# A change to a kernel

A Trainium2 kernel in raw Bass. Each change is traced through the code before it is run; then its result is given, and at the end why.

## The inputs

From the reference program:

~~~python
D_MODEL = 1024
BATCH = 1
SEQ = 512
DEPTH = 1
HEAD_DIM = 128
HEADS_PER_GROUP = 4
DILATION_GROUPS = ((128, 1), (512, 4), (2048, 16))
N_GROUPS = 3
ATT_WIDTH = HEADS_PER_GROUP * HEAD_DIM
QKV_WIDTH = N_GROUPS * ATT_WIDTH
BAND_BLOCK = 128
LRU_WIDTH = D_MODEL
LRU_BLOCKS = 16
LRU_BLOCK_DIM = LRU_WIDTH // LRU_BLOCKS
CONV_WIDTH = 4
LRU_C = 8.0
N_BRANCHES = 2
NORM_EPS = 1e-6
NEG_INF = -1e30
SPLIT_SIZES = (QKV_WIDTH, QKV_WIDTH, QKV_WIDTH, ATT_WIDTH, LRU_WIDTH, LRU_WIDTH, N_BRANCHES * D_MODEL)
IN_WIDTH = 3 * QKV_WIDTH + ATT_WIDTH + 2 * LRU_WIDTH + N_BRANCHES * D_MODEL
DEPTH_2 = 2
HEAD_DIM_2 = 64
GM_GROUPS = 4
GM_CHUNK = 128
GM_WIDTH = GM_GROUPS * HEAD_DIM_2
DA_HEADS = 4
DA_QK_DIM = HEAD_DIM_2 // 2
DA_V_DIM = HEAD_DIM_2
DA_QK_WIDTH = DA_HEADS * 2 * DA_QK_DIM
DA_WIDTH = DA_HEADS * DA_V_DIM
NSA_HEADS = 8
NSA_KV_GROUPS = 2
NSA_WIDTH = NSA_HEADS * HEAD_DIM_2
NSA_KV_WIDTH = NSA_KV_GROUPS * HEAD_DIM_2
CMP_LEN = 32
CMP_STRIDE = 16
SLC_LEN = 64
def setup_inputs(seed=0):
    out = dict(first_inputs(seed))
    for name, value in second_inputs(seed + 1).items():
        if name != "x":
            out[name + "_2"] = value
    return out
def setup_inputs(seed=0):
    import zlib
    import numpy as np
    out = dict(_drawn_inputs(seed))
    spreads = {}
    factors = {'b_mod': 4.075,
     'g_pre': 3.17,
     'conv_b': 6.705,
     'b_rg': 64.0,
     'b_ig': 52.069,
     'g_post': 3.913,
     'gm_ln_g_2': 8.0,
     'gm_b_s_2': 2.962,
     'da_lambda_2': 8.0,
     'da_sub_g_2': 6.299,
     'nsa_cmp_pe_2': 48.731}
    for name, (base, spread) in spreads.items():
        noise = np.random.default_rng([zlib.crc32(name.encode()), seed]).standard_normal(out[name].shape)
        drawn = base * np.exp(spread * noise) if base else spread * noise
        out[name] = __import__('jax').numpy.asarray(drawn.astype(out[name].dtype))
    for name, factor in factors.items():
        out[name] = (out[name] * factor).astype(out[name].dtype)
    return out
~~~

## The kernel

This version passes the check below. Parts that the changes do not touch are left out, as marked.

~~~python
import math
import numpy as np
import concourse.bass as bass
from concourse import mybir
F32 = mybir.dt.float32
F32R = mybir.dt.float32r
ALU = mybir.AluOpType
ACT = mybir.ActivationFunctionType
AX = mybir.AxisListType.X
NEG = -1.0e30
BIG = 3.0e38
EPS = 1e-6
S = 512
# ... lines 14 to 16 left out
def host_constants():
# ... lines 18 to 21 left out
    c["ones"] = np.ones((128, 128), np.float32)
# ... lines 23 to 65 left out
RES = ["ident", "ones", "bones", "tril", "C", "R64", "ca", "any", "quad"]
# ... lines 67 to 72 left out
    def up(self, key, by=1):
        self.n += by
        self.new[key] = self.n
        return self.sem, by
# ... lines 77 to 84 left out
    def up(self, key, lets=None):
        if lets is not None:
            self.let[lets] = (self.name, key)
        return super().up(key)
    def wait_ge(self, sig, key):
        v = sig.value(key)
        if v > self.seen.get(sig.name, 0):
            self.e.wait_ge(sig.sem, v)
            self.seen[sig.name] = v
class Banks:
    def __init__(self, tiles, old):
        self.t, self.turn, self.held, self.at, self.let = tiles, {}, [None] * 8, {}, old.get("let", {})
    def take(self, key, ring):
        n = self.turn.get(ring, 0)
        self.turn[ring] = n + 1
        i = ring[n % len(ring)]
        before, self.held[i], self.at[key] = self.held[i], key, i
        return self.t[i], self.let.get(before)
    def of(self, key):
        return self.t[self.at[key]]
# ... lines 105 to 213 left out
M_DENSE, M_ROPE, M_SC, M_TR, M_OD, M_HB = (0, 1), (2,), (3, 4), (5,), (6,), (7,)
N_SC, N_TR, N_OC, N_AUX = (2, 3), (4, 5), (6, 7), (7,)
M_FIRST = (0, 1, 3, 4)
O1_ROWS, O2_ROWS = (2, 3, 4, 0), (1, 5, 6, 7)
def build(nc, A, out, old):
# ... lines 219 to 233 left out
    ps = Banks([nc.alloc_psum_tensor(f"bank{i}", [128, 512], F32) for i in range(8)], old)
# ... lines 235 to 246 left out
    ident, ones = cst["ident"], cst["ones"]
    tmp = [sb(f"tmp{i}", 512) for i in range(5)]
# ... lines 249 to 292 left out
    gmb, wsT = here("gmb", 256), here("wsT", 512)
# ... lines 294 to 335 left out
    place_of, prior, holder = {index["wo", 2]: 3, index["wo", 3]: 4}, {}, [None] * 5
# ... lines 337 to 342 left out
        prior[i] = [h for h in reversed(holder[place_of[i]] or [])]
# ... lines 344 to 391 left out
    def act_w(name, ahead=1, last=1):
        for i, h in due("act", name, ahead, last):
# ... lines 394 to 405 left out
            nc.scalar.activation(o, r, ACT.Copy).then_inc(*w_hi.up((i, h)))
# ... lines 407 to 429 left out
    def bank(key, ring):
        t, let = ps.take(key, ring)
        if let is not None:
            pe.wait_ge(engines[let[0]], let[1])
        return t
# ... lines 435 to 468 left out
    def turn(o, i):
        n = i.shape[0]
        return nc.tensor.transpose(o, i, ident[0:n, 0:n])
# ... lines 472 to 510 left out
    def pe_ada(n, ring):
# ... lines 512 to 514 left out
        for i in range(0, wd, 128):
            m = turn(t[:, i:i + 128], ada_acc(n)[:, i:i + 128])
# ... lines 517 to 540 left out
    def pe_sums(st, hv):
        t = bank(("nrm", st, hv), F_AUX)
        pe.wait_ge(dve, ("na", st, 6, hv))
        nc.tensor.matmul(t[:, COLS[hv]], ones, nacc[:, COLS[hv]], start=True, stop=False)
        pe.wait_ge(act, ("sq", st, 7, hv))
        nc.tensor.matmul(t[:, COLS[hv]], ones, sq7[:, COLS[hv]], start=False, stop=True).then_inc(*pe.up(("nrm", st, hv)))
# ... lines 547 to 551 left out
    def act_rstd(st, hv, key, lets, rstd=rstd):
# ... lines 553 to 590 left out
    def act_split(key, c, src, by):
        act.wait_ge(dve, by)
        nc.scalar.activation(a_hi[:, c, :], src, ACT.Copy).then_inc(*act.up(("ah",) + key))
# ... lines 594 to 671 left out
    def pe_vectors(g):
# ... lines 673 to 675 left out
        turn(t[:, 0:n], vs[g][0:n, 0:128]).then_inc(*pe.up(("vec", g)))
# ... lines 677 to 680 left out
    def pe_start():
        pe.wait_ge(ld_res[0], 0)
        for tb in range(4):
            for hf in range(2):
                t = bank(("xt", tb, hf), B_DENSE)
                pe.wait_ge(ld_x[tb], 0)
                for c in range(4):
                    m = turn(t[:, c * 128:c * 128 + 128], xs[tb][:, (hf * 4 + c) * 128:(hf * 4 + c) * 128 + 128])
# ... lines 689 to 691 left out
    def pe_rstd():
        t = bank(("nrm", "b1"), (7,))
        pe.wait_ge(dve, "diag")
        nc.tensor.matmul(t[:, :], ones, nacc[:, :], start=True, stop=True).then_inc(*pe.up(("nrm", "b1")))
# ... lines 696 to 702 left out
    def pe_presum(q):
        pe.wait_ge(dve, ("msum", q))
        nc.tensor.matmul(ps.of(("mt", q))[:, :], ones, msum[q][:, :], start=False, stop=True).then_inc(*pe.up(("mt", q)))
    def pe_norm(st, hv, cs):
        t = bank(("nrm", st, hv), F_AUX) if cs[0] == 0 else ps.of(("nrm", st, hv))
        for c in cs:
            pe.wait_ge(act, ("sqp", st, hv, c))
            nc.tensor.matmul(t[:, COLS[hv]], ones, tmp[c % 4][:, COLS[hv]], start=c == 0, stop=c == NK - 1).then_inc(
# ... lines 711 to 746 left out
    def act_chunk(q):
        for c in (2 * q, 2 * q + 1):
# ... lines 749 to 755 left out
            nc.scalar.activation(h_hi[:, c, :], tmp[c % 4][:, :], ACT.Copy).then_inc(*act.up(("hh", "b1", c)))
# ... lines 757 to 832 left out
    def pool_start():
# ... lines 834 to 839 left out
        for k in range(min(PRESUM), NK):
            v.tensor_scalar(cb[k][:, :], ones, csil[:, k:k + 1], None, ALU.mult).then_inc(
# ... lines 842 to 877 left out
    def act_u(c):
        act.wait_ge(pe, ("U", c))
        act.wait_ge(dve, ("conv", c - 2) if c >= 2 else ("pad", c))
        nc.scalar.activation(upad[c % 2][:, 3:515], ps.of(("U", c))[:, :], ACT.Copy).then_inc(
# ... lines 882 to 1146 left out
    def pe_att(j):
# ... lines 1148 to 1171 left out
        before = None
        for b, n0, n1 in ATT_PARTS:
            t = bank(("at", j, b, n0), A_TR)
            pe.wait_ge(act, ("ae", j, b))
            for i, (_, _, off) in enumerate(blocks(b)[n0:n1]):
                m = turn(t[:, i * 128:i * 128 + 128], Es[b % 2][:, off:off + 128])
# ... lines 1178 to 1193 left out
        for b in range(4):
            m = turn(t[:, b * 128:b * 128 + 128], ot[j % 2][:, b * 128:b * 128 + 128])
# ... lines 1196 to 1199 left out
    def copy_part(e, j, b, n0, n1):
# ... lines 1201 to 1207 left out
        if e is act:
            nc.scalar.activation(tmp[n % 3][:, 0:w], src, ACT.Copy).then_inc(
# ... lines 1210 to 1249 left out
    def act_att(j):
# ... lines 1251 to 1255 left out
        def scaled(b):
# ... lines 1257 to 1261 left out
            nc.scalar.activation(ot[j % 2][:, b * 128:b * 128 + 128], ps.of(("ob", j))[:, b * 128:b * 128 + 128], ACT.Copy,
# ... lines 1263 to 1267 left out
        before = None
# ... lines 1269 to 1319 left out
    def act_attention():
        att = None
        for s, name, j, done in att_sequence():
# ... lines 1323 to 1325 left out
            for m in range(4 if name[0] == "pa" else 2):
# ... lines 1327 to 1331 left out
                if name[0] == "qk" and m == 0:
# ... lines 1333 to 1338 left out
                    nc.scalar.activation(qk2[jh % 2][0][:, g * 512:g * 512 + 512], ps.of(key)[:, :], ACT.Copy).then_inc(
                        *act.up(("q", jh, g), lets=key))
                elif name[0] == "v" and m == 1:
                    act.wait_ge(pe, key)
                    nc.scalar.activation(vg[:, name[2], 2:4, :], ps.of(key)[:, :].rearrange("p (t n) -> p t n", t=2),
                                         ACT.Copy).then_inc(*act.up(name + (1,), lets=key))
# ... lines 1345 to 1432 left out
    def act_wo(c, hv):
# ... lines 1434 to 1438 left out
        nc.scalar.activation(outin[:, c, cols], ps.of(("wo", c, hv))[:, cols], ACT.Copy, scale=gp[:, c:c + 1]).then_inc(
# ... lines 1440 to 1444 left out
    def act_out():
        for c in range(NK):
# ... lines 1447 to 1449 left out
            nc.scalar.activation(h_hi[:, c, :], outin[:, c, :], ACT.Copy).then_inc(*act.up(("hh", "wo", 0, c)))
# ... lines 1451 to 1693 left out
    ld_ws, ld_bs = sig("ws_in"), sig("bs_in")
# ... lines 1695 to 1715 left out
    def act_rope(l, key, p):
# ... lines 1717 to 1719 left out
        nc.scalar.activation(pair(p)[0][:, :], ps.of(key)[:, :], ACT.Copy).then_inc(*act.up(("rq", l, p), lets=key))
# ... lines 1721 to 1740 left out
    def pe_da(l):
        od = [None]
        def step(s):
            if s < 16:
                c, b, par = DA_ITEMS[s]
                w = (b + 1) * 128
                for m in range(2):
                    t = bank(("ds", l, s, m), M_SC)
# ... lines 1749 to 1769 left out
            if 0 <= n < 16:
# ... lines 1771 to 1773 left out
                for i in range(b + 1):
                    m = turn(t[:, i * 128:i * 128 + 128], E5[2 * n % 7][:, i * 128:i * 128 + 128])
                m.then_inc(*pe.up(("dt", l, n)))
            if s in (12, 20):
                c = s // 20
                t = bank(("db", l, c), M_SC[1:] if c else M_ROPE)
# ... lines 1780 to 1787 left out
    def da_copy(e, l, n):
# ... lines 1789 to 1795 left out
        if e is act:
            nc.scalar.activation(pt, src, ACT.Copy).then_inc(*act.up(("dp", l, n), lets=("dt", l, n)))
# ... lines 1798 to 1841 left out
    def act_da(l):
        def first_map(n):
# ... lines 1844 to 1847 left out
            nc.scalar.activation(E0, E0, ACT.Copy, scale=sts[n][:, 2:3]).then_inc(*act.up(("dk", l, n)))
        for s in range(22):
# ... lines 1850 to 1862 left out
            if s in (11, 19):
# ... lines 1864 to 1866 left out
                nc.scalar.activation(o, ps.of(("od", l, c))[:, :], ACT.Copy).then_inc(*act.up(("do", l, c), lets=("od", l, c)))
# ... lines 1868 to 1915 left out
    def act_hidden(l, m):
        t = ps.of(("hb", l, m))
        act.wait_ge(pe, ("hb", l, m))
        nc.scalar.activation(hsum[0:64, :], t[64:128, 0:256], ACT.Copy).then_inc(*act.up(("h1", l, m)))
    def act_hidden_silu(l, m):
        z = gmb[0:64, 0:256]
# ... lines 1922 to 1924 left out
        nc.scalar.activation(z, z, use(ACT.Ln), bias=ones[0:64, 0:1]).then_inc(*act.up(("h4", l, m)))
        act.wait_ge(act, PREV)
        nc.scalar.activation(z, z, use(ACT.Exp), scale=-1.0).then_inc(*act.up(("hs", l, m)))
    def dve_hidden_silu(l, m):
        z = gmb[0:64, 0:256]
# ... lines 1930 to 1935 left out
    def pe_hidden_turn(l, m):
        t = bank(("ht", l, m), N_TR if m else M_ROPE)
        pe.wait_ge(dve, ("h5", l, m))
        for hc in range(2):
            i = turn(t[:, hc * 64:hc * 64 + 64], gmb[0:64, hc * 128:hc * 128 + 128])
        i.then_inc(*pe.up(("ht", l, m)))
    def act_hidden_turn(l, m):
        act.wait_ge(pe, ("ht", l, m))
        nc.scalar.activation(hid[m][:, :], ps.of(("ht", l, m))[:, 0:128], ACT.Copy).then_inc(
# ... lines 1945 to 1954 left out
    def act_kc(l):
        act.wait_ge(pe, ("hk", l))
        nc.scalar.activation(lamt[:, 0:64], ps.of(("hk", l))[:, 0:64], ACT.Copy).then_inc(*act.up(("ka", l), lets=("hk", l)))
# ... lines 1958 to 1996 left out
    def pe_gates(l):
        t = bank(("gt", l), M_ROPE)
        pe.wait_ge(act, ("ng", l))
        for tb in range(4):
            m = turn(t[:, tb * 128:tb * 128 + 128], pair(10)[0][:, tb * 128:tb * 128 + 128])
        m.then_inc(*pe.up(("gt", l)))
    def pe_cs(l, b):
        t = bank(("cs", l, b), (M_SC[0:1], M_TR, N_AUX, N_AUX)[b])
# ... lines 2005 to 2010 left out
    def dve_cm(l, b):
        e3 = EC[:, 0:256].rearrange("p (h c) -> p h c", h=8)
        lC = stl[b % 2][:, 0:8]
        ca = cst["ca"][:, b * 32:b * 32 + 32].unsqueeze(1).to_broadcast((128, 8, 32))
        dve.wait_ge(pe, ("ct", l, b - 1) if b else ("dt", l, 13))
# ... lines 2016 to 2018 left out
        dve.wait_ge(dve, PREV)
        nc.vector.tensor_reduce(lC, e3, AX, ALU.max).then_inc(*dve.up(("cx", l, b)))
        dve.wait_ge(dve, PREV)
        nc.vector.tensor_tensor(e3, e3, lC.unsqueeze(2).to_broadcast((128, 8, 32)), ALU.subtract).then_inc(
            *dve.up(("cd", l, b)))
    def act_ce(l, b):
        act.wait_ge(dve, ("cd", l, b))
        nc.scalar.activation(EC[:, 0:256], EC[:, 0:256], use(ACT.Exp), scale=0.125).then_inc(*act.up(("ce", l, b)))
    def dve_cn(l, b):
        e3 = EC[:, 0:256].rearrange("p (h c) -> p h c", h=8)
        g4 = gates[:, :].rearrange("p (t h r) -> p t h r", t=4, r=3)
        lC = stl[b % 2][:, 0:8]
        dve.wait_ge(act, ("ce", l, b))
        nc.vector.tensor_reduce(lC, e3, AX, ALU.add).then_inc(*dve.up(("cl", l, b)))
        dve.wait_ge(dve, PREV)
        nc.vector.reciprocal(lC, lC).then_inc(*dve.up(("cr", l, b)))
        dve.wait_ge(dve, PREV)
        nc.vector.scalar_tensor_tensor(lC, lC, cst["any"][:, b:b + 1], g4[:, b, :, 0], ALU.mult, ALU.mult).then_inc(
            *dve.up(("cg", l, b)))
        dve.wait_ge(dve, PREV)
        nc.vector.tensor_tensor(e3, e3, lC.unsqueeze(2).to_broadcast((128, 8, 32)), ALU.mult).then_inc(
            *dve.up(("cn", l, b)))
    def act_pc(l, b):
        act.wait_ge(pe, ("ct", l, b))
        if b == 0:
            act.wait_ge(dve, ("rd", l, 9))
            act.wait_ge(dve, ("kc", l, 1))
        nc.scalar.activation(pcT[:, :].rearrange("p (g s) -> p g s", g=2)[:, :, b * 128:b * 128 + 128],
                             ps.of(("ct", l, b))[:, 0:256].rearrange("p (g s) -> p g s", g=2), ACT.Copy).then_inc(
                                 *act.up(("pc", l, b), lets=("ct", l, b)))
    def nsa_E(s, par):
        return (E5[0:6] + exs)[2 * (s % 4) + par]
    def nsa_P(s, par):
        return tmp[3 + 2 * (s % 2) + par]
    EC = E5[6]
    def pe_nsa(l):
        oc = {}
        def compressed(c, start):
            g = c // 2
            pe.wait_ge(dve, ("vb", l))
            pe.wait_ge(act, ("pc", l, 3))
            return nc.tensor.matmul(oc[c][:, :], VB[:, c * 128:c * 128 + 128], pcT[:, g * 512:g * 512 + 512],
                                    start=start, stop=True, skip_group_check=not start)
        def scores(s):
            c, b, br = NSA_ITEMS[s]
            w, g = (b + 1) * 128, c // 2
            pe.wait_ge(dve, ("rd", l, 9))
            pe.wait_ge(cross_in[br], l)
            t = [bank(("ns", l, s, par), N_SC) for par in range(2)]
            for par in range(2):
                r = slice(par * 64, par * 64 + 64)
                k0 = (g ^ par) * 512
                nc.tensor.matmul(t[par][:, 0:w], nq[r, c * 512 + b * 128:c * 512 + b * 128 + 128],
                                 (ks, kw)[br][r, k0:k0 + w], start=True, stop=True).then_inc(
                                     *pe.up(("ns", l, s, par)))
        def turns(n):
            b = NSA_ITEMS[n][1]
            for par in range(2):
                t = bank(("nt", l, n, par), N_TR)
                pe.wait_ge(dve, ("nn", l, n, par))
                for i in range(b + 1):
                    m = turn(t[:, i * 128:i * 128 + 128], nsa_E(n, par)[:, i * 128:i * 128 + 128])
                m.then_inc(*pe.up(("nt", l, n, par)))
        def values(n):
            c, b, br = NSA_ITEMS[n]
            g = c // 2
            if n % 8 == 0:
                oc[c] = bank(("oc", l, c), N_OC[c % 2:c % 2 + 1])
                if c:
                    compressed(c, True)
                else:
                    nc.tensor.matmul(oc[c][:, :], cst["C"][:, 0:128], cst["C"], start=True, stop=True)
            for par in range(2):
                pe.wait_ge(*nsa_copier(l, n, par))
            pe.wait_ge(dve, ("vsw", l, 0))
            pe.wait_ge(act, ("vsw", l, 1))
            for i in range(b + 1):
                v = vsw[:, i * 256 + br * 128 + g * 64:i * 256 + br * 128 + g * 64 + 64]
                for par in range(2):
                    m = nc.tensor.matmul(oc[c][par * 64:par * 64 + 64, b * 128:b * 128 + 128], v,
# ... lines 2099 to 2120 stand in the diff
                pe_cs(l, (s + 2) // 2)
            if s == 5:
                t = bank(("wt", l), N_TR)
                pe.wait_ge(pool, ("tril", l, 3))
# ... lines 2125 to 2137 stand in the diff
                c = s // 16
                bo = bank(("bo", l, c), N_OC[0:1])
                pe.wait_ge(act, ("wt", l))
                for tb in range(4):
                    tb2, i = tb // 2, tb % 2
                    pe.wait_ge(dve, ("gm", l, tb2))
                    for g in (2 * c, 2 * c + 1):
                        m = nc.tensor.matmul(bo[g % 2 * 64:g % 2 * 64 + 64, tb * 128:tb * 128 + 128],
                                             tmp[1 + tb2][:, i * 256 + g * 64:i * 256 + g * 64 + 64],
                                             wsT[:, g * 128:g * 128 + 128], start=True, stop=True)
                m.then_inc(*pe.up(("bo", l, c)))
            yield
    def nsa_copier(l, n, par):
        return (act if par else dve), ("np", l, n, par)
    def nsa_copy(e, l, n):
        if not 0 <= n < 32:
            return
        par = 1 if e is act else 0
        w = (NSA_ITEMS[n][1] + 1) * 128
        e.wait_ge(pe, ("nt", l, n, par))
        if n >= 2:
            e.wait_ge(pe, ("nv", l, n - 2))
        src, pt = ps.of(("nt", l, n, par))[:, 0:w], nsa_P(n, par)[:, 0:w]
        if e is act:
            act.wait_ge(dve, ("rd", l, 9))
            nc.scalar.activation(pt, src, ACT.Copy).then_inc(*act.up(("np", l, n, par), lets=("nt", l, n, par)))
        else:
            nc.vector.tensor_copy(pt, src).then_inc(*dve.up(("np", l, n, par), lets=("nt", l, n, par)))
    def oc_done(l, c):
        return ("oc", l, 0) if c == 0 else ("nv", l, 8 * c + 7)
    OC_STEP = (12, 20, 28, 35)
    def dve_nsa(l):
        def smallest(s):
            c, b, br = NSA_ITEMS[s]
            w = (b + 1) * 128
            for par in range(2):
                st = sts[2 * (s % 8) + par]
                if s >= 4:
                    dve.wait_ge(pe, ("nt", l, s - 4, par))
                dve.wait_ge(pe, ("ns", l, s, par))
                nc.vector.tensor_tensor_reduce(nsa_E(s, par)[:, 0:w], ps.of(("ns", l, s, par))[:, 0:w],
                                               cst["C"][:, 512 - w:512], -NSC, BIG, ALU.add, ALU.min,
                                               st[:, 0:1]).then_inc(*dve.up(("nm", l, s, par), lets=("ns", l, s, par)))
        def norm(n):
            c, b, br = NSA_ITEMS[n]
            w = (b + 1) * 128
            both = small[:, 384 + 8 * (n % 8):392 + 8 * (n % 8)].rearrange("p (a f) -> p a f", a=2)
            dve.wait_ge(act, ("ne", l, n, 1))
            nc.vector.reciprocal(both[:, :, 2:3], both[:, :, 1:2]).then_inc(*dve.up(("nr", l, n)))
            for par in range(2):
                st, q = sts[2 * (n % 8) + par], b * 24 + (2 * c + par) * 3 + 1 + br
                E = nsa_E(n, par)[:, 0:w]
                dve.wait_ge(dve, ("nr", l, n))
# ... lines 2191 to 2199 stand in the diff
                c = s // 16
                dve.wait_ge(pe, ("bo", l, c))
                dve.wait_ge(act, ("gmb", l))
                nc.vector.scalar_tensor_tensor(
                    tmp[c][:, :].rearrange("p (n t) -> p n t", n=4),
                    ps.of(("bo", l, c))[:, :].rearrange("p (n t) -> p n t", n=4), V(f"ln_g{l}", c, 1),
                    gmb[:, c * 128:c * 128 + 128].unsqueeze(1).to_broadcast((128, 4, 128)), ALU.mult,
                    ALU.add).then_inc(*dve.up(("g7", l, c), lets=("bo", l, c)))
            if s in (14, 17):
                c = s // 17
                dve.wait_ge(act, ("gu", l, c))
                dve.wait_ge(dve, PREV)
                nc.vector.tensor_tensor(tmp[c][:, :], tmp[c][:, :], gmu[:, c * 512:c * 512 + 512], ALU.mult).then_inc(
                    *dve.up(("g8", l, c)))
            if s == 0:
                dve_hidden(l, 1)
            if s == 1:
                dve_hidden_silu(l, 1)
            if s == 4:
                dve_vc(l)
            if s in (1, 3, 5):
                dve_cm(l, s // 2 + 1)
            if s in (2, 4, 6):
                dve_cn(l, s // 2)
            if s in OC_STEP:
                c = OC_STEP.index(s)
                dve.wait_ge(act, ("ah", ("m", l), 4 + c))
                nc.vector.tensor_tensor(a_lo[:, 4 + c, :], ps.of(("oc", l, c))[:, :], a_hi[:, 4 + c, :].bitcast(F32),
                                        ALU.subtract).then_inc(*dve.up(("a", ("m", l), 4 + c), lets=("oc", l, c)))
            for tb2, s0 in ((0, 5), (1, 9)):
                v0, m8 = tmp[1 + tb2], stl[tb2][:, 8:16]
                v3 = v0[:, :].rearrange("p (g d) -> p g d", g=8)
                q3 = tmp[0][:, :].rearrange("p (g d) -> p g d", g=8)
                mb = m8.unsqueeze(2).to_broadcast((128, 8, 64))
                if s == s0:
                    dve.wait_ge(act, ("gl", l, tb2))
                    nc.vector.tensor_reduce(m8, v3, AX, ALU.add).then_inc(*dve.up(("g1", l, tb2)))
                    dve.wait_ge(dve, PREV)
                    nc.vector.tensor_scalar(m8, m8, 1.0 / 64, None, ALU.mult).then_inc(*dve.up(("g2", l, tb2)))
                    dve.wait_ge(dve, PREV)
                    nc.vector.tensor_tensor(v3, v3, mb, ALU.subtract).then_inc(*dve.up(("g3", l, tb2)))
                if s == s0 + 2:
                    dve.wait_ge(act, ("g4", l, tb2))
                    nc.vector.tensor_reduce(m8, q3, AX, ALU.add).then_inc(*dve.up(("g5", l, tb2)))
                if s == s0 + 4:
                    dve.wait_ge(act, ("g6", l, tb2))
                    nc.vector.tensor_tensor(v3, v3, mb, ALU.mult).then_inc(*dve.up(("gm", l, tb2)))
            if s in (15, 18):
                c = s // 18
                dve_split((("m", l), c), c, tmp[c][:, :])
# ... lines 2250 to 2255 stand in the diff
                    E, st = nsa_E(s, par)[:, 0:(b + 1) * 128], sts[2 * (s % 8) + par]
                    act.wait_ge(dve, ("nm", l, s, par))
                    nc.scalar.activation(E, E, use(ACT.Exp), scale=-1.0, bias=st[:, 0:1],
                                         accum_out=st[:, 1:2]).then_inc(*act.up(("ne", l, s, par)))
            nsa_copy(act, l, s - 3)
            if s == 0:
# ... lines 2262 to 2268 stand in the diff
            if s == 5:
# ... lines 2270 to 2276 stand in the diff
                c = OC_STEP.index(s)
                act.wait_ge(pe, oc_done(l, c))
                nc.scalar.activation(a_hi[:, 4 + c, :], ps.of(("oc", l, c))[:, :], ACT.Copy).then_inc(
                    *act.up(("ah", ("m", l), 4 + c)))
            for tb2, s0 in ((0, 5), (1, 9)):
                v0, m8 = tmp[1 + tb2], stl[tb2][:, 8:16]
                if s == s0 + 1:
                    act.wait_ge(dve, ("g3", l, tb2))
                    if tb2:
                        act.wait_ge(dve, ("g5", l, 0))
                    nc.scalar.activation(tmp[0][:, :], v0[:, :], ACT.Square).then_inc(*act.up(("g4", l, tb2)))
                if s == s0 + 3:
                    act.wait_ge(dve, ("g5", l, tb2))
                    nc.scalar.activation(m8, m8, use(ACT.Ln), scale=1.0 / 64, bias=eps_c).then_inc(*act.up(("gn", l, tb2)))
                    act.wait_ge(act, PREV)
                    nc.scalar.activation(m8, m8, use(ACT.Exp), scale=-0.5).then_inc(*act.up(("g6", l, tb2)))
            if s in (15, 18):
                c = s // 18
                act_split((("m", l), c), c, tmp[c][:, :], ("g8", l, c))
            yield
    def pe_mixer(l):
        st = ("m", l)
        pe_first(st, [((n, l), [(n, l, 0), (n, l, 1)]) for n in ("dq", "dk")], M_FIRST)
        u = unit(("xa", l))
        for m in range(2):
            key = ("xa", l, m)
            dense(("xa", l), [(key, bank(key, M_DENSE))], u, m * 128, H, NK)
        u = unit(("dv", l))
        for m in range(2):
            key = ("dv", l, m)
            natural(("dv", l), key, bank(key, M_DENSE), u, m)
        da = pe_da(l)
        def hook(k):
            if k % 4 == 3:
                next(da, None)
        def one(name, u, m):
            key = name + (m,)
            dense(name, [(key, bank(key, M_DENSE))], u, m * 128, H, NK, hook=hook)
        def compressing(m, hf):
            pe_hidden(l, m, hf)
            next(da, None)
        u = unit(("nq", l, 0))
        one(("nq", l, 0), u, 0)
        one(("nq", l, 0), u, 1)
        compressing(0, 0)
        u = unit(("nq", l, 1))
        one(("nq", l, 1), u, 0)
        one(("nq", l, 1), u, 1)
        compressing(0, 1)
        u = unit(("kk", l))
        one(("kk", l), u, 0)
        one(("kk", l), u, 1)
        compressing(1, 0)
        one(("ng", l), unit(("ng", l)), 0)
        pe_hidden_turn(l, 0)
        compressing(1, 1)
        pe_gates(l)
        pe_kc(l)
        u = unit(("vv", l))
        for m in range(2):
            def vv_hook(i, k):
                if k == NK - 1:
                    next(da, None)
                    if (m, i) == (0, 0):
                        pe_kc_turn(l)
                    if (m, i) == (1, 0):
                        pe_cs(l, 0)
            key = ("vv", l, m)
            natural(("vv", l), key, bank(key, M_DENSE), u, m, vv_hook)
        nsa = pe_nsa(l)
        u = unit(("gv", l))
        for m in range(2):
            key = ("gv", l, m)
            natural(("gv", l), key, bank(key, M_DENSE), u, m, lambda i, k: next(nsa) if k % 4 == 3 else None)
        u = unit(("gu", l))
        for m in range(2):
            key = ("gu", l, m)
            dense(("gu", l), [(key, bank(key, M_DENSE))], u, m * 128, H, NK, hook=lambda j: next(nsa) if j % 2 else None)
        for hf in range(2):
            u = unit(("o1", l, hf))
            for m in range(4):
                c = hf * 4 + m
# ... lines 2359 to 2367 left out
    def act_nat(name, l, dst):
        act.wait_ge(pe, (name, l, 1))
        nc.scalar.activation(dst[:, 512:1024], ps.of((name, l, 1))[:, :], ACT.Copy).then_inc(
# ... lines 2371 to 2375 left out
    def act_xa(l, m):
        key = ("xa", l, m)
        act.wait_ge(pe, key)
        for g in range(2):
            for par in range(2):
                q = m * 512 + g * 256
                fin = (g, par) == (1, 1)
                nc.scalar.activation(xa[par * 64:par * 64 + 64, q:q + 256], ps.of(key)[g * 64:g * 64 + 64, par:512:2],
                                     ACT.Copy).then_inc(*act.up(key if fin else key + (g, par), lets=key if fin else None))
    def act_mixer(l):
# ... lines 2386 to 2424 left out
        nc.scalar.activation(pair(10)[0][:, :], ps.of(("ng", l, 0))[:, :], ACT.Copy).then_inc(
# ... lines 2426 to 2437 left out
        act_ce(l, 0)
# ... lines 2439 to 2594 left out
    def sp_mixer(l):
# ... lines 2596 to 2616 left out
        nc.sync.dma_start(tmp[0][0:1, 0:512], A["gm_b_s_2"][l:l + 1].rearrange("o g t -> o (g t)")).then_inc(*ld_bs.up(l, 16))
# ... lines 2618 to 2625 left out
    def pe_columns(hv):
# ... lines 2627 to 2631 left out
        for tb in (2 * hv, 2 * hv + 1):
            cols = slice(tb * 128, tb * 128 + 128)
            nc.tensor.matmul(t[:, tb:tb + 1], nacc[:, cols], ones[:, 0:1], start=True, stop=False)
            m = nc.tensor.matmul(t[:, tb:tb + 1], sq7[:, cols], ones[:, 0:1], start=False, stop=True)
        m.then_inc(*pe.up(("nrm", "end", hv)))
    def pe_finish(tb, hf, blocks=None):
        key = ("out", tb, hf)
        t = ps.of(key) if blocks == (7,) else bank(key, F_DENSE)
        for c in blocks or range(hf * 4, hf * 4 + 4):
            pe.wait_ge(dve, ("fin", c) if c < 4 else ("fin", tb // 2, c))
            m = turn(t[:, c % 4 * 128:c % 4 * 128 + 128], x[:, c, tb * 128:tb * 128 + 128])
# ... lines 2643 to 2792 left out
~~~

## The check

Each version is built for the chip and then run in the instruction-level simulator with its race detector on. The run must end, and the outputs must be finite and agree with the reference within bounds. A version can fail by a data race, a semaphore race, a deadlock, NaN or inf, wrong values, a read of memory that it has not written, or a refusal by the build. The simulator fills memory that was never written with NaN and refuses most reads of bytes that still belong to an earlier tile.

## Change 1, to the kernel above

~~~diff
--- before.py
+++ after.py
@@ -2099,22 +2099,34 @@
                                          nsa_P(n, par)[:, i * 128:i * 128 + 128], start=False, stop=i == b,
                                          skip_group_check=True)
             m.then_inc(*pe.up(("nv", l, n)))
+        def compressed_turns(b):
+            t = bank(("ct", l, b), N_TR if b else M_SC[1:])
+            pe.wait_ge(dve, ("cn", l, b))
+            for g in range(2):
+                m = turn(t[:, g * 128:g * 128 + 128], EC[:, g * 128:g * 128 + 128])
+            m.then_inc(*pe.up(("ct", l, b)))
+        def bias_rows():
+            t = bank(("bs", l), N_TR)
+            pe.wait_ge(ld_bs, l)
+            for g in range(4):
+                m = nc.tensor.matmul(t[g % 2 * 64:g % 2 * 64 + 64, g // 2 * 128:g // 2 * 128 + 128], ones[0:1, 0:64],
+                                     tmp[0][0:1, g * 128:g * 128 + 128], start=True, stop=True)
+            m.then_inc(*pe.up(("bs", l)))
         for s in range(36):
             if s < 32:
                 scores(s)
+            if s == 3:
+                pe_hidden_turn(l, 1)
+            if s == 4:
+                compressed_turns(1)
+            if s == 7:
+                bias_rows()
             if 0 <= s - 3 < 32:
                 turns(s - 3)
             if 0 <= s - 4:
                 values(s - 4)
-            if s == 2:
-                pe_hidden_turn(l, 1)
-            if s in (1, 3, 5, 7):
-                b = s // 2
-                t = bank(("ct", l, b), N_TR if b else M_SC[1:])
-                pe.wait_ge(dve, ("cn", l, b))
-                for g in range(2):
-                    m = turn(t[:, g * 128:g * 128 + 128], EC[:, g * 128:g * 128 + 128])
-                m.then_inc(*pe.up(("ct", l, b)))
+            if s in (1, 5, 7):
+                compressed_turns(s // 2)
             if s == 4:
                 pe_vc(l)
             if s in (0, 2, 5):
@@ -2125,13 +2137,6 @@
                 for g in range(4):
                     m = turn(t[:, g * 128:g * 128 + 128], tmp[2][:, g * 128:g * 128 + 128])
                 m.then_inc(*pe.up(("wt", l)))
-            if s == 6:
-                t = bank(("bs", l), N_TR)
-                pe.wait_ge(ld_bs, l)
-                for g in range(4):
-                    m = nc.tensor.matmul(t[g % 2 * 64:g % 2 * 64 + 64, g // 2 * 128:g // 2 * 128 + 128], ones[0:1, 0:64],
-                                         tmp[0][0:1, g * 128:g * 128 + 128], start=True, stop=True)
-                m.then_inc(*pe.up(("bs", l)))
             if s == 11:
                 compressed(0, False).then_inc(*pe.up(("oc", l, 0)))
             if s in (14, 16):
@@ -2191,9 +2196,12 @@
                 nc.vector.tensor_scalar(E, E, st[:, 2:3], gates[:, q:q + 1], ALU.mult, ALU.mult).then_inc(
                     *dve.up(("nn", l, n, par)))
         for s in range(36):
+            if s == 3:
+                nsa_copy(dve, l, 0)
             if s < 32:
                 smallest(s)
-            nsa_copy(dve, l, s - 3)
+            if s > 3:
+                nsa_copy(dve, l, s - 3)
             if 0 <= s - 1 < 32:
                 norm(s - 1)
             if s in (14, 16):
@@ -2250,6 +2258,8 @@
             yield
     def act_nsa(l):
         for s in range(36):
+            if s == 2:
+                act_ce(l, 1)
             if s < 32:
                 c, b, br = NSA_ITEMS[s]
                 for par in range(2):
@@ -2262,7 +2272,7 @@
                 act_hidden_silu(l, 1)
             if s == 2:
                 act_hidden_turn(l, 1)
-            if s in (2, 4, 6):
+            if s in (4, 6):
                 act_ce(l, s // 2)
             if s in (1, 3, 5, 7):
                 act_pc(l, s // 2)
@@ -2270,7 +2280,7 @@
                 act.wait_ge(pe, ("wt", l))
                 act.wait_ge(dve, ("vb", l))
                 nc.scalar.activation(wsT[:, :], ps.of(("wt", l))[:, :], ACT.Copy).then_inc(*act.up(("wt", l), lets=("wt", l)))
-            if s == 6:
+            if s == 7:
                 act.wait_ge(pe, ("bs", l))
                 nc.scalar.activation(gmb[:, :], ps.of(("bs", l))[:, 0:256], ACT.Copy).then_inc(*act.up(("gmb", l), lets=("bs", l)))
             if s in OC_STEP:
~~~

### Trace

1. The hunks in order.
 - PE: `pe_hidden_turn(l, 1)` moves from the end of s=2 to s=3 before `turns(0)`. The b=1 turns (bank key `("ct", l, 1)`) move from the end of s=3 to s=4 before `turns(1)`. The `("bs", l)` matmuls move from s=6 to s=7 before `turns(4)`. All take ring `N_TR = (4, 5)`. Compressed turns 0, 2 and 3 stay at 1, 5 and 7.
 - PE: the old `bs` block is removed.
 - DVE: `nsa_copy(dve, l, 0)` moves ahead of `smallest(3)`.
 - ACT: `act_ce(l, 1)` moves to the head of s=2, and the later list becomes `(4, 6)`.
 - ACT: the copy into `gmb` moves from s=6 to s=7.

2. Does the order of takes on ring (4, 5) change? Before: ht1, nt0.0, nt0.1, ct1, nt1.0, nt1.1 and so on, then nt3.0, nt3.1, bs, nt4.0, nt4.1, ct3. After: the same sequence, because each moved block crosses only a step boundary and `scores`, which uses (2, 3). Banks 4 and 5 therefore get the same tenants. `pe_cs(l, 2)` now precedes ht1, but it takes bank 7. Its inner lines are left out.

3. Hidden turn at PE s=3: can it stall? `scores(3)` needs banks 2 and 3, released by `smallest(2)` on DVE. ht1 waits `("h5", l, 1)` from `dve_hidden_silu` at DVE s=1. ACT at s=2 waits `("ht", l, 1)` after its two exps of s=2, which need only `("nm", l, 2, par)`. nt0.1 takes the bank of ht1 and needs `act_hidden_turn`, whose printed predecessors do not need nt0.1. This is free of a cycle.

4. `act_ce(l, 1)` at the head of ACT s=2 waits `("cd", l, 1)`, from `dve_cm(l, 1)` at DVE s=1. That waits `("ct", l, 0)`, issued at the end of PE s=1, and on cs 1, issued at PE s=0. `smallest(1)` and `norm(0)` ahead of it need scores 1 and `("ne", l, 0, 1)`, both earlier. The exp in EC still follows the subtract and precedes `("cn", l, 1)`, which waits `("ce", l, 1)`. The bytes and the order are kept.

5. Copy 0 on DVE before `smallest(3)`: it waits `("nt", l, 0, 0)`, which PE issues at s=3 after `scores(3)`. `scores(3)` needs only `smallest(2)`. `scores(4)` needs `smallest(3)`, after the copy. Then ct1 takes the bank of nt0.0, released by that copy, and waits `("cn", l, 1)`, DVE s=2. nt1.1 takes the bank of ct1, released by `act_pc(l, 1)` at ACT s=3, and nothing before that needs nt1.1. `dve_cm(l, 2)` at DVE s=3 waits ct1, whose own needs are earlier on DVE. The new `if s > 3` keeps copies 1 to 31, and s < 3 was empty. No cycle arises here.

6. Who touches the source of the bias rows? SP writes `tmp[0][0:1, 0:512]` by DMA under `ld_bs`, and PE reads `tmp[0][0:1, g * 128:g * 128 + 128]` in `bias_rows`. ACT also writes that buffer: with `(tb2, s0) = (0, 5)`, at s=6 it runs `nc.scalar.activation(tmp[0][:, :], v0[:, :], ACT.Square)`. Its printed wait is `act.wait_ge(dve, ("g3", l, tb2))`; the extra g5 wait applies only to tb2=1.

7. What held the Square behind the PE read? In the old code ACT s=6 ran `act.wait_ge(pe, ("bs", l))` in the gmb block, which stands above the `tb2` loop. So the Square of s=6 followed the matmuls. Now that wait stands in s=7, after the Square has been issued. The remaining ACT waits at s=6 are nm 6, `("nt", l, 3, 1)`, `("nv", l, 1)`, rd 9, `("cd", l, 3)` and g3. The latest PE event there, nt3.1, is issued at PE s=6, before `bias_rows` at PE s=7. None covers the read.

8. Could the reverse order hold, with the PE read known to follow the Square? `bias_rows` waits `ld_bs`, which is a load, and the release of its bank, two takes after nt3.0. That release is the DVE copy `("np", l, 3, 0)`, at DVE s=6. DVE's first printed wait on a Square is `("g4", l, 0)` at s=7. `scores(7)` needs `smallest(6)`, also not behind the Square. `values(2)` waits ACT's copy `("np", l, 2, 1)`, issued at ACT s=5. Neither side is therefore ordered with the other. The Trainium skill's overview says each engine has its own instruction stream and that unsynchronised access to one memory is a hazard. Row 0 of `tmp[0]`, 512 fp32 values, is read by PE and overwritten by ACT with no edge between them. If the Square lands first, the bias becomes squares.

9. Does the moved copy also affect the bank ring? At PE s=7: bs takes bank X, nt4.0 takes Y, nt4.1 takes X again. `bank` makes nt4.1 wait for `("gmb", l)` on ACT. On ACT s=7 the order is the exps, `nsa_copy(act, l, 4)`, `act_pc(l, 3)`, then the gmb copy. `nsa_copy(act, l, 4)` begins with `e.wait_ge(pe, ("nt", l, 4, 1))`. PE waits for gmb before nt4.1, and ACT waits for nt4.1 before gmb. That is a cycle on every schedule. In the old code gmb was at ACT s=6, ahead of that copy, so the cycle was not there.

10. Which comes first? The Square belongs to ACT s=6 and `bias_rows` precedes nt4.1 on PE, so both unordered accesses execute before either queue stalls. ACT passes s=6 with needs that PE s=6 and DVE s=5 and 6 meet. The race detector therefore has its pair before the simulator runs out of progress.

11. Remaining places: `compressed_turns(2)` and `(3)` keep their positions, the DVE g7 block at s=14 still waits gmb, and EC for b=2 and 3 is unchanged.

12. Forecast: two faults come from moving the gmb copy to ACT s=7. The unordered pair on `tmp[0]` is executed in layer 0 before the certain cycle between nt4.1 and gmb closes, so a data race is the likelier first report. A stall is the close second, should the detector not flag that pair.

Verdict before the run: it fails with a data race (chance of passing: 2 in 100).

### Result

The version failed with a data race.

~~~text
RaceCondition: Single-core race (core 0)
READ(tmp0_61) without proper synchronization with prior op WRITE(tmp0_61) which is Activation instruction #653, but this READ is only synchronized with Activation instructions through #648.
Prior Instruction I-16375 : ACT Activation out=[dt.float32@tmp0_61_set:[[512, 128], [1, 512]]] in=[dt.float32@tmp1_62_set:[[512, 128], [1, 512]], 0, 1, 0] func=ActivationFunctionType.Square  update:S[act_done]++1
Current Instruction I-6662 :  PE Matmult wait:S[bs_in]>=16 out=[dt.float32@bank4_set:[[512, 64], [1, 128]]] in=[dt.float32@tmp0_61_set:[[512, 1], [1, 128]], dt.float32@res_60_set+128:[[1288, 1], [1, 64]]] start_tensor_calc=True stop_tensor_calc=True tile_size=(32, 64) tile_position=(0, 0) 
~~~

## Trying a fix

Steps 6 to 8 found it: Square #653 (I-16375) writes `tmp0_61`; bias matmul I-6662, knowing ACT only through #648, reads it unordered. ACT must wait for `("bs", l)` before the Square. Returning the gmb copy to ACT s=6 supplies that and also breaks step 9's cycle.

~~~diff
--- before.py
+++ after.py
@@ -2281,5 +2281,5 @@
                 act.wait_ge(dve, ("vb", l))
                 nc.scalar.activation(wsT[:, :], ps.of(("wt", l))[:, :], ACT.Copy).then_inc(*act.up(("wt", l), lets=("wt", l)))
-            if s == 7:
+            if s == 6:
                 act.wait_ge(pe, ("bs", l))
                 nc.scalar.activation(gmb[:, :], ps.of(("bs", l))[:, 0:256], ACT.Copy).then_inc(*act.up(("gmb", l), lets=("bs", l)))
~~~

The Square again follows the bias matmuls, and nt4.1 gets its bank without ACT step 7. The new risk is ACT step 6 waiting for PE step 7. `scores(7)` needs `smallest(6)`, and the bank of bs needs DVE copy 3; neither needs anything after that ACT wait. Left-out lines or another moved block could still hide a fault, but the printed order shows none. Chance of passing: 92 in 100.

The patched version passed the check.

The run passes the check, so neither the race nor the stall of step 9 stops the patched version; it was not run on a chip. The patch cures the fault and keeps `bias_rows` at PE s=7. It gives up the later gmb copy: ACT s=6 now waits for PE s=7, so its Square cannot overlap the bias matmuls. The other hunks passed together with it, and no run tested one alone.

## Why change 1 failed

A read on one engine and a later write on another need a wait, or a chain of waits, between them that covers the read; a bank release or a wait made for another buffer supplies it only where it covers that read. Before the change `act.wait_ge(pe, ("bs", l))` stood in ACT s=6, above the `tb2` loop, and protected row 0 of `tmp[0]` as well as the gmb copy.

A chip could be harmed: the Trainium skill's architecture page calls unsynced concurrent access to one memory a real hazard, and here bias values can become squares.

The trace in hindsight. Steps 7 and 8 decided it and hold: the `bs` wait had left ACT s=6, and no PE wait covered the Square. By the printed order, ACT s=6 issues two exps, copy 3, `act_ce(l, 3)` and then the Square, so #648 is likely the `wsT` copy, whose release nt3.1 awaits.

Step 8 cites `("np", l, 2, 1)`, while the furthest ACT event that PE is printed to await before `bias_rows` is that `wsT` copy, which ACT issues after it.

The cycle of step 9 recounts: bs in bank 4, nt4.0 in 5, nt4.1 in 4. No run shows it, since the race was reported first. `act_pc(l, 3)` also stood ahead of gmb and waits for turns that PE issues behind nt4.1. In the patched version gmb stands in ACT s=6, ahead of both waits, and what it needs, `bias_rows`, precedes nt4.1 on PE.

Steps 2, 3 and 4 touched left-out lines (in step 4, the wait on cs 1), without weight.

To carry over. When a wait moves to a later step of one engine's queue, list the instructions on that queue that now stand ahead of it. Check each write to a buffer that the awaited work reads, and each access to a buffer that it writes, for another wait that covers it. Then check whether one of these instructions waits for work that needs the bank whose release stands behind the moved wait.
